# A change to a kernel

A Trainium2 kernel in raw Bass. Each change is traced through the code before it is run; then its result is given, and at the end why.

## The inputs

From the reference program:

~~~python
D_MODEL = 1024
BATCH = 1
SEQ = 256
DEPTH = 1
CHUNK = 64
N_MEM = 256
SB_HEADS = 8
SB_HEAD_DIM = 64
SB_WIDTH = SB_HEADS * SB_HEAD_DIM
SB_BLOCK = 128
CONV_CH = 256
CONV_WIDTH = 31
SSM_CH = 256
SSM_GROUP = 16
SSM_GROUPS = SSM_CH // SSM_GROUP
SSM_STATE = 64
MIX_WIDTH = SB_WIDTH + CONV_CH + SSM_CH
IN_PROJ = 3 * SB_WIDTH + 2 * CONV_CH + SSM_CH
XA_HEADS = 4
XA_HEAD_DIM = D_MODEL // XA_HEADS
XA_WIDTH = XA_HEADS * XA_HEAD_DIM
FFN_HIDDEN = ((int(math.ceil(8 * D_MODEL / 3)) + 255) // 256) * 256
EPS = 1e-6
DEPTH_2 = 2
GRID_W = 64
QBLOCK = 128
NORM_EPS = 1e-6
ROPE_THETA = 10000.0
NEG_INF = -1e30
MLA_HEADS = 8
MLA_Q_RANK = 384
MLA_KV_RANK = 256
MLA_NOPE = 64
MLA_ROPE = 32
MLA_V = 64
DIL_PAIRS = ((128, 1), (512, 4), (2048, 16))
DIL_HALF = 64
DIL_SLOTS = 4
DIL_GROUPS = len(DIL_PAIRS)
DIL_HEADS = DIL_SLOTS * DIL_GROUPS
DIL_HEAD_DIM = 64
GQA_HEADS = 16
GQA_KV_HEADS = 4
GQA_HEAD_DIM = 64
FFN_HIDDEN_2 = -(-8 * D_MODEL // (3 * 256)) * 256
def setup_inputs(seed=0):
    out = dict(first_inputs(seed))
    for name, value in second_inputs(seed + 1).items():
        if name != "x":
            out[name + "_2"] = value
    return out
def setup_inputs(seed=0):
    import zlib
    import numpy as np
    out = dict(_drawn_inputs(seed))
    spreads = {}
    factors = {'norm_mix_g': 2.799,
     'sb_q_norm_g': 8.0,
     'sb_k_norm_g': 8.0,
     'conv_ln_g': 5.487,
     'conv_ln_b': 5.408,
     'ssm_lam_re': 8.0,
     'branch_norm_g': 3.388,
     'norm_xa_g': 8.0,
     'norm_mem_g': 8.0,
     'xa_q_norm_g': 8.0,
     'xa_k_norm_g': 8.0,
     'norm_ffn_g': 4.391,
     'mix_norm_ab_2': 8.0,
     'mla_q_norm_2': 8.0,
     'mla_kv_norm_2': 8.0,
     'mix_norm_c_2': 8.0,
     'gqa_q_norm_2': 8.0,
     'gqa_k_norm_2': 8.0,
     'ffn_norm_2': 3.854,
     'final_norm_2': 2.837}
    for name, (base, spread) in spreads.items():
        noise = np.random.default_rng([zlib.crc32(name.encode()), seed]).standard_normal(out[name].shape)
        drawn = base * np.exp(spread * noise) if base else spread * noise
        out[name] = __import__('jax').numpy.asarray(drawn.astype(out[name].dtype))
    for name, factor in factors.items():
        out[name] = (out[name] * factor).astype(out[name].dtype)
    return out
~~~

## The kernel

This version passes the check below. Parts that the changes do not touch are left out, as marked.

~~~python
import math
from contextlib import ExitStack
import concourse.bass as bass
from concourse import mybir
F32 = mybir.dt.float32
F32R = mybir.dt.float32r
ALU = mybir.AluOpType
ACT = mybir.ActivationFunctionType
AX = mybir.AxisListType
P = 128
T = 256
TT = T // P
D = 1024
KC = D // P
# ... lines 15 to 18 left out
SLOTS = 3
LN_EXP_TABLES = "natural_log_exp_and_others"
VECTORS = [
# ... lines 22 to 28 left out
ROW = {}
_r = 0
for _n, _k in VECTORS:
    ROW[_n] = _r
    _r += _k
ROWS = _r
# ... lines 35 to 41 left out
        self.pieces = []
# ... lines 43 to 45 left out
        self.bank = {}
# ... lines 47 to 49 left out
        self.tiles = 0
# ... lines 51 to 56 left out
    def tile(self, name, idx, engine, ends=None, bank=None):
        self.tile_no[name, idx] = self.tiles
        self.bank_no[name, idx] = len(self.ring)
        self.bank[name, idx] = len(self.ring) % 4 if bank is None else bank
# ... lines 61 to 95 left out
def make_plan():
# ... lines 97 to 129 left out
    p.tile("lat", 0, "act")
    p.tile("lat", 1, "act", ("ab", "lat", 0))
    p.tile("lat", 2, "act")
    p.tile("lat", 3, "act", ("ab", "lat", 1))
    p.tile("lat", 4, "act")
    p.tile("lat", 5, "dve", ("ab", "lat", 2))
# ... lines 136 to 163 left out
    p.splits = [s for s in p.splits if s[0] < len(p.pieces)]
    p.split_no = {s: n for n, s in enumerate(p.splits)}
# ... lines 166 to 173 stand in the diff
    names += [("xq", h, 1) for h in range(4)]
    names += [("norm", 3, 0), ("norm", 4, 0), ("lat", 0, 2), ("lat", 1, 1), ("norm", 5, 0), ("norm", 6, 0)]
    names += [("g", j, 1) for j in G_ORDER]
    names += [("norm", 7, 0)]
    no, group, at = {}, {}, 0
    for n, (name, idx, k) in enumerate(names):
# ... lines 180 to 230 left out
def build(nc, ins, out, consts, const_at, early_consts):
    plan = make_plan()
    stat_no, group_no = make_stats()
    pieces = plan.pieces
    ctx = ExitStack()
    with ctx:
        def sb(name, shape, dt=F32):
            return ctx.enter_context(nc.sbuf_tensor(name, shape, dt))
        def sem(name):
            return ctx.enter_context(nc.semaphore(name))
        bank = [ctx.enter_context(nc.psum_tensor(f"bank{i}", [P, 512], F32)) for i in range(8)]
# ... lines 242 to 244 left out
        xT = sb("xT", [P, KC, T])
        act_hi = sb("act_hi", [P, KC, T], F32R)
        act_lo = sb("act_lo", [P, KC, T], F32R)
        mem_pair = sb("mem_pair", [P, 2, KC, T], F32R)
        mem_hi, mem_lo = mem_pair[:, 0], mem_pair[:, 1]
        cst = sb("cst", [P, early_consts])
        ones = sb("ones", [P, P])
        negones = sb("negones", [P, P])
        eps = sb("eps", [P, 1])
        col = sb("col", [P, ROWS])
        log_dt = sb("log_dt", [P, 16])
        tap = sb("tap", [P, 62])
        qscale = sb("qscale", [P, 4])
        sq = sb("sq", [P, 2, 512])
        rms = sb("rms", [P, 2, 512])
        hf = sb("hf", [P, 2, 512])
# ... lines 261 to 281 left out
        ident, blocks, negtri, seen = (const(n) for n in ("ident", "blocks", "negtri", "seen"))
# ... lines 283 to 287 left out
        x_tok = room(TT, D, at=0)
        m_tok = room(TT, D)
        rows = room(P, at=after_kv)
        tap_rows = room(P)
# ... lines 292 to 298 left out
        gate = room(2, T)
# ... lines 300 to 309 left out
        o_sb = room(4, T)
# ... lines 311 to 332 left out
        lat = room(6, T, at=0)
# ... lines 334 to 352 left out
        final_gain = room(D)
        y_tok = room(TT, D)
        hid_hi, hid_lo = act_hi[:, 0:2, :], act_lo[:, 0:2, :]
        x_rms = sb("x_rms", [P, T])
        x_eps = sb("x_eps", [P, T])
# ... lines 358 to 366 stand in the diff
        s_split_hi = sem("weights_hi_ready"); s_split_lo = sem("weights_lo_ready")
        tile_done = sem("tile_done")
        ev = {"act": sem("tile_evacuated_act"), "dve": sem("tile_evacuated_dve")}
        act_step = sem("act_step"); dve_step = sem("dve_step"); pool_step = sem("pool_step")
        s_tr = sem("transposed"); s_trev = sem("transposes_evacuated")
        s_sq = sem("squares_ready"); s_ss = sem("squares_summed")
        s_rms = sem("rms_ready")
        s_hf = sem("normed_ready"); s_hhi = sem("act_hi_ready"); s_h = sem("act_ready")
        s_res = sem("residual_ready")
        s_xsq = sem("x_squares_ready"); s_acc = sem("x_squares_added"); s_xss = sem("x_squares_summed")
        s_xhi = sem("x_hi_ready"); s_xlo = sem("x_lo_ready")
        s_colx = sem("x_rms_columns_out"); s_col = sem("x_rms_columns"); s_den = sem("mean_square_ready")
        ev["res"] = s_res
        s_gate_e = sem("gate_exp_ready"); s_gate = sem("gate_scaled"); s_up = sem("up_scaled"); s_hsum = sem("hidden_halves_added"); s_act = sem("gate_activated"); s_ff = sem("hidden_ready")
        s_ffhi = sem("hidden_hi_ready"); s_fflo = sem("hidden_lo_ready")
        s_coef = sem("ssm_coef"); s_angle = sem("ssm_angle")
        s_bc_nat = sem("ssm_matrices_laid"); s_bcT = sem("ssm_matrices_transposed"); s_bc_ev = sem("ssm_matrices_ready")
        s_bu = sem("bu_done"); s_bu_ev = sem("bu_evacuated"); s_bu_free = sem("bu_used")
        s_state = sem("states_ready"); s_yq = sem("ssm_y_done"); s_y = sem("ssm_y_ready")
        s_z = sem("sb_scores"); s_ln = sem("sb_log1p"); s_l = sem("sb_softplus"); s_incl = sem("sb_sums")
        s_w = sem("sb_weights"); s_sbo = sem("sb_out"); s_sbev = sem("sb_out_evacuated")
        s_rotr = sem("rotations_ready"); s_conv_in = sem("conv_in_ready"); s_diag = sem("conv_diagonals_ready")
        s_cv = sem("conv_taps_done"); s_cvp = sem("conv_parts_out"); s_cvs = sem("conv_parts_summed")
        s_cvy = sem("conv_evacuated")
        s_conv = sem("conv_step"); s_conv_pe = sem("conv_products"); s_conv_act = sem("conv_act")
# ... lines 392 to 401 left out
        def ring_bank(name, idx):
            return bank[plan.bank[name, idx]]
        def tile_value(name, idx):
            return plan.tile_no[name, idx] + 1
        def evac_wait(eng, name, idx):
            who, n = plan.evac[name, idx]
            eng.wait_ge(ev[who], n)
        def split_value(g, h):
            return plan.split_no[g, h] + 1
# ... lines 411 to 422 left out
        def half_words(g):
            kc, n = piece_shape(pieces[g]) if not str(pieces[g][0]).startswith("ffn") else (8, 256)
            return kc * n // 2
        def weights(name):
            g = plan.piece_no[name]
            kc, n = piece_shape(name)
            return [w[g % SLOTS][:, 0:kc * n].rearrange("p (c n) -> p c n", c=kc) for w in (whi, wlo)]
        SQ = {k: v for k, v in group_no.items()}
# ... lines 431 to 437 stand in the diff
                                                + [("g", j) for j in G_ORDER])}
        BRANCH_TILES = ((4, 6), (6, 8), (0, 2), (2, 4))
        LAT_TILES = ((0, 2), (2, 3), (3, 5))
        RES = {2: 0, 3: 1, 4: 2, 5: 3, 6: 4, 7: 5}
        XT = {n: KC * k for n, k in RES.items()}
        CONV_CENTRED, CONV_NORMED, CONV_OUT = 1, 2, 3
        SLOT_A, SLOT_B = 0, 1
        NORM_GAIN = {0: ROW["norm_mix_g"], 1: ROW["norm_mem_g"], 2: ROW["norm_xa_g"], 3: ROW["norm_ffn_g"],
                     4: ROW["mix_norm_ab_2"], 5: ROW["ffn_norm_2"], 6: ROW["mix_norm_c_2"],
                     7: ROW["ffn_norm_2"] + 8}
        FFN_WEIGHTS = [(ins["ffn_w_in"][0], ins["ffn_w_out"][0]),
                       (ins["ffn_w_in_2"][0], ins["ffn_w_out_2"][0]),
                       (ins["ffn_w_in_2"][1], ins["ffn_w_out_2"][1])]
        XA_UNITS = [(h, (2 * h, 2 * h + 2)) for h in range(4)]
        MLA_UNITS = [(4 + h // 2, (h // 2, h // 2 + 1)) if h % 2 else None for h in range(8)]
        OHI = {no: no + 1 for no in range(8)} | {("dil", k): 9 + k for k in range(2)} | {no: no + 3 for no in range(8, 16)}
        XA_BANKS = (7, 2, 6, 7)
# ... lines 455 to 461 stand in the diff
            return bank[a % 2 if a < 12 else a % 4]
        def bu_bank(s):
            return {0: 5, 1: 6}.get(s, 4)
        conv_banks = (bank[7], bank[6])
        def lat_flat(a, b):
            return lat[:, a:b, :].rearrange("p c t -> p (c t)")
# ... lines 468 to 474 stand in the diff
                return ev["dve"], plan.evac[name, 2 * idx + 1][1]
            if name == "g":
                return ev["dve"], (plan.evac["gq", 2 * idx + 1] if idx < 4 else plan.evac["gk", 1])[1]
            if name == "ln":
                return s_conv, CONV_NORMED
            if name == "branch":
                return s_hf, HF["branch", 0] + {1: 1, 2: 2, 0: 4}[idx]
            return s_hf, HF["lat", 0] + (2 if idx == 0 else 3)
        block = ctx.enter_context(nc.Block())
        @block.sync
        def _(sp):
            def dst(g, kc, n):
                return raw[g % SLOTS][:, 0:kc * n].rearrange("p (c n) -> p c n", c=kc)
            def slot_free(g):
                if g >= SLOTS:
                    sp.wait_ge(s_split_lo, max(split_value(g - SLOTS, 0), split_value(g - SLOTS, 1)))
# ... lines 491 to 496 left out
            def load(name):
                g = plan.piece_no[name]
                kc, n = piece_shape(name)
                slot_free(g)
                landed = s_landed[g % SLOTS]
                kind, j = name[0], name[-1]
                if kind == "w_in":
                    src = columns(ins["w_in"][0], kc, W_IN[name[1]] + 256 * j, n)
                elif kind == "ab":
                    src = columns(ins["w_in_ab_2"][0], kc, AB[name[1]] + 256 * j, n)
                elif kind == "uq":
                    src = ins["mla_w_uq_2"][0].rearrange("(c p) h d -> p c (h d)", p=P)[:, :, 384 * j:384 * j + n]
                elif kind == "ukv":
                    src = ins["mla_w_ukv_2"][0].rearrange("(c p) h d -> p c (h d)", p=P)
                elif kind == "gq":
                    w = ins["gqa_w_q_2"][0].rearrange("(c p) (h d) -> p c h d", p=P, d=64)
                    for r in range(2):
                        for half in range(2):
                            head = 8 * (j // 2) + 4 * half + 2 * (j % 2) + r
                            sp.dma_start(dst(g, kc, n)[:, :, 128 * r + 64 * half:128 * r + 64 * half + 64],
                                         w[:, :, head, :]).then_inc(landed, 16)
                    return
                elif kind == "gqa_wo":
                    w = ins["gqa_w_o_2"][0].rearrange("(g k r d) n -> k d g r n", g=2, k=2, r=4, d=64)
                    for half in range(2):
                        for pair in range(2):
                            sp.dma_start(dst(g, kc, n)[64 * half:64 * half + 64, 4 * pair:4 * pair + 4, :],
                                         w[half, :, pair, :, 256 * j:256 * j + n]).then_inc(landed, 16)
                    return
                else:
                    src = columns(ins[PLAIN[kind]][0], kc, 256 * j, n)
                sp.dma_start(dst(g, kc, n), src).then_inc(landed, 16)
            def load_ffn(f):
                w_in, w_out = FFN_WEIGHTS[f]
                gates = w_in.rearrange("(c p) n -> p c n", p=P)
                base = plan.ffn_piece[f]
                def chunk(i, steady):
                    for k in range(3):
                        g = base + k
                        if steady:
                            v1 = max(split_value(g + 3, 0), split_value(g + 3, 1))
                            v2 = max(split_value(g + 6, 0), split_value(g + 6, 1))
                            if isinstance(i, int):
                                sp.wait_ge(s_split_lo, max(split_value(g + 3 * i - 3, 0), split_value(g + 3 * i - 3, 1)))
                            else:
                                sp.wait_ge(s_split_lo, (i - 2) * (v2 - v1) + v1)
                        else:
                            slot_free(g)
                        landed = s_landed[g % SLOTS]
                        if k < 2:
                            to = raw[g % SLOTS][:, :].rearrange("p (c h n) -> p c h n", c=KC, h=2)
                            for half in range(2):
                                sp.dma_start(to[:, :, half, :],
                                             gates[:, :, bass.ds(i * 256 + half * HIDDEN + k * 128, 128)]).then_inc(landed, 16)
                        else:
                            to = raw[g % SLOTS][:, :].rearrange("p (j n) -> p j n", j=2)
                            sp.dma_start(to, w_out[bass.ds(i * 256, 256), :].rearrange("(j p) n -> p j n", p=P))\
                              .then_inc(landed, 16)
                chunk(0, False)
# ... lines 556 to 564 stand in the diff
                    for half in range(2):
                        sp.dma_start(rows[r0:r0 + 1, 64 * half:64 * half + 64], v[0:1, :]).then_inc(s_rows, 16)
                else:
                    flat = v if len(v.shape) == 1 else (v.rearrange("a n -> (a n)") if len(v.shape) == 2
# ... lines 569 to 575 stand in the diff
                        done.add(f)
                        load_ffn(f)
                else:
                    load(name)
            by_token = out[0].rearrange("(t p) d -> p t d", p=P)
            sp.wait_ge(s_fine, 2)
            sp.dma_start(by_token[:, 0, :], y_tok[:, 0, :]).then_inc(s_store, 16)
            for half in range(2):
                sp.wait_ge(s_fine, 3 + half)
                at_ = slice(512 * half, 512 * half + 512)
                sp.dma_start(by_token[:, 1, at_], y_tok[:, 1, at_]).then_inc(s_store, 16)
            sp.wait_ge(s_store, 48)
        @block.gpsimd
        def _(pool):
            pool.memset(ones[:], 1.0).then_inc(pool_step, 1)
            pool.memset(negones[:], -1.0).then_inc(pool_step, 1)
# ... lines 592 to 597 stand in the diff
                pool.dma_start(c_raw[:, k, :, :], ins[n][0].rearrange("(a g) h q -> (g h) a q", a=2)).then_inc(s_bc, 16)
            pool.dma_start(pw2, ins["conv_pw2_w"][0].rearrange("(c p) n -> p c n", p=P)).then_inc(s_wsmall, 16)
            pool.dma_start(glu, ins["ssm_glu_w"][0].rearrange("(c p) n -> p c n", p=P)).then_inc(s_wsmall, 16)
            def add_squares(n):
# ... lines 602 to 606 left out
                pool.tensor_tensor(x_sum[:], hf[:, 0, :], hf[:, 1, :], ALU.add).then_inc(s_acc, 1)
                for j in range(2):
                    pool.wait_ge(s_xsq, at_ + 3 + j)
                    pool.wait_ge(s_acc, at_ + 1 + j)
                    pool.tensor_tensor(x_sum[:], x_sum[:], hf[:, j, :], ALU.add).then_inc(s_acc, 1)
# ... lines 612 to 615 left out
            pool.dma_start(late, consts[:, early_consts:]).then_inc(s_late, 16)
            for n in range(4, 8):
                add_squares(n)
            pool.dma_start(final_gain, ins["final_norm_2"].rearrange("(a n) -> a n", a=1).to_broadcast([P, D])).then_inc(s_gain, 16)
        @block.scalar
        def _(act):
# ... lines 622 to 626 left out
            def split(g, h):
                landed, free = split_waits(g, h)
                if free is not None:
                    act.wait_ge(tile_done, free)
                act.wait_ge(s_landed[g % SLOTS], landed)
                n = half_words(g)
                act.activation(whi[g % SLOTS][:, h * n:h * n + n], raw[g % SLOTS][:, h * n:h * n + n], ACT.Copy)\
                   .then_inc(s_split_hi, 1)
            def after(name, idx):
                for g, h in plan.ends[name, idx]:
                    if g < len(pieces):
                        split(g, h)
            def tile_in(name, idx):
                act.wait_ge(tile_done, tile_value(name, idx))
                return ring_bank(name, idx)
# ... lines 642 to 646 left out
            def squares(stat, number, src, width):
                n = SQ[stat] + number
                if n >= 2:
                    act.wait_ge(s_ss, n - 1)
                act.activation(sq[:, n % 2, 0:width], src, ACT.Square).then_inc(s_sq, 1)
            def x_high(n, m):
                g_ = NORM_GAIN[n] + m
                act.wait_ge(s_res, XT[n] + m + 1)
                act.activation(mem_hi[:, m, :], xT[:, m, :], ACT.Copy, scale=col[:, g_:g_ + 1]).then_inc(s_xhi, 1)
            def x_rms_of(n):
# ... lines 657 to 662 left out
                act.activation(r, ss, ACT.Ln, scale=1.0 / D, bias=eps[:, 0:1]).then_inc(s_rms, 1)
                act.wait_ge(s_rms, 2 * k + 1)
                act.activation(x_rms[:], r, ACT.Exp, scale=-0.5).then_inc(s_rms, 1)
            def x_rms_columns(n):
                k = 1 if n == 4 else 2
                act.wait_ge(s_col, k)
                act.activation(x_rms_col[:], bank[3 + 2 * k][:, 0:4].rearrange("p (t k) -> p t k", t=2), ACT.Copy).then_inc(s_colx, 1)
                act.wait_ge(s_colx, k)
            def rms_from(stat, width=T):
                n = stat_no[stat]
                act.wait_ge(s_den, DEN[stat] + 1)
                r = rms[:, n % 2, 0:width]
                act.activation(r, r, ACT.Ln).then_inc(s_rms, 1)
                act.wait_ge(s_rms, 2 * n + 1)
# ... lines 677 to 683 stand in the diff
                    act.wait_ge(*release)
                r = rms[:, n % 2, 0:width]
# ... lines 686 to 724 stand in the diff
                return act.activation(dst, dst, ACT.Exp, scale=-1.0)
# ... lines 726 to 739 stand in the diff
            act.activation(sin_, angle, ACT.Sin).then_inc(s_angle, 1)
            act.activation(half_sin, angle, ACT.Sin, scale=0.5).then_inc(s_angle, 1)
# ... lines 742 to 756 stand in the diff
                    act.wait_ge(s_rotr, 2)
                if s >= 2:
                    act.wait_ge(s_bu_free, s // 2)
                act.activation(bu[:, s % 2, :, :], bank[bu_bank(s)][:].rearrange("p (r t) -> p r t", r=2), ACT.Copy)\
                   .then_inc(s_bu_ev, 1)
            def qk_squares(j):
                for k, n in enumerate("qk"):
                    b = tile_in(n, j)
# ... lines 765 to 774 left out
            def conv_part_out():
                act.wait_ge(s_cv, 2)
                act.activation(conv_part, conv_banks[1][:], ACT.Copy).then_inc(s_cvp, 1)
# ... lines 778 to 900 left out
            def attend(first, count, probs_, probsT_, out_units, started=None, ahead=None):
                for i in range(count + 3):
# ... lines 903 to 906 left out
                    if i < count:
# ... lines 908 to 911 left out
                        for t in range(TT):
                            e = act.activation(probs_[:, a % 2, t, :], score_bank(a)[:, t * T:t * T + T], ACT.Exp,
                                               bias=nmax[:, a, t:t + 1], accum_out=rsum[:, a, t:t + 1])
# ... lines 915 to 927 left out
            def unit_out(act, unit, a):
                no, tiles = unit
# ... lines 930 to 995 left out
                b = tile_in("lat", i)
# ... lines 997 to 1070 left out
            def attend_pairs(first, pairs):
                for i in range(pairs + 3):
# ... lines 1073 to 1077 left out
                    for half in range(2):
                        a = first + 2 * i + half
                        if i < pairs:
# ... lines 1081 to 1083 left out
                            for t in range(TT):
                                e = act.activation(gprobs[:, a % 4, t, :], score_bank(a)[:, t * T:t * T + T], ACT.Exp,
                                                   bias=nmax[:, a, t:t + 1], accum_out=rsum[:, a, t:t + 1])
# ... lines 1087 to 1105 left out
            for t in range(TT):
                for half in range(2):
                    act.wait_ge(s_fin, 2 * t + half + 1)
                    act.activation(sq[:, half, :], bank[4 + 2 * t + half][:], ACT.Square,
                                   accum_out=final_sums[:, t, half:half + 1]).then_inc(s_mean, 1)
# ... lines 1111 to 1119 left out
        def _(dve):
# ... lines 1121 to 1127 left out
            def split(g, h):
                dve.wait_ge(s_split_hi, split_value(g, h))
                n = half_words(g)
                at_ = slice(h * n, h * n + n)
                dve.tensor_tensor(wlo[g % SLOTS][:, at_], raw[g % SLOTS][:, at_],
                                  whi[g % SLOTS][:, at_].bitcast(F32), ALU.subtract).then_inc(s_split_lo, 1)
            def after(name, idx):
                for g, h in plan.ends[name, idx]:
                    if g < len(pieces):
                        split(g, h)
            def scaled(dst, src, gain, stat, at_=0):
                r = rms[:, stat % 2, at_:at_ + T]
                return dve.scalar_tensor_tensor(dst, src, gain, r, ALU.mult, ALU.mult)
            def rms_wait(stat):
                dve.wait_ge(s_rms, 2 * stat_no[stat] + 2)
            def lower(hi, lo, k, number, width=512):
                dve.wait_ge(s_hhi, number + 1)
                dve.tensor_tensor(lo, hf[:, k % 2, 0:width], hi.bitcast(F32), ALU.subtract).then_inc(s_h, 1)
            def hf_free(what, k):
# ... lines 1147 to 1177 stand in the diff
            (dt_, lrdt, angle, mag, sin_, half_sin, cos_, ar, ai, den, fr, fi, t0, t1, turns, wr, wi) = \
                (ssm_col[:, k, :] for k in range(17))
            lr = col[:, ROW["ssm_lam_re"]:ROW["ssm_lam_re"] + 8]
            li = col[:, ROW["ssm_lam_im"]:ROW["ssm_lam_im"] + 8]
# ... lines 1182 to 1194 left out
            step(dve.tensor_scalar(t1, t0, 16.0, None, ALU.mult))
# ... lines 1196 to 1198 left out
                step(mul(phase[:, w], x.unsqueeze(2).to_broadcast([P, 8, 16]), steps16))
            reduce(phase, phase_tmp)
# ... lines 1201 to 1215 stand in the diff
            step(mul(t1, li, li))
            step(dve.tensor_tensor(den, t0, t1, ALU.add))
# ... lines 1218 to 1223 left out
            step(mul(fi, ai, lr))
            step(mul(t1, t0, li))
            step(dve.tensor_tensor(fi, fi, t1, ALU.subtract))
# ... lines 1227 to 1232 stand in the diff
            fib = fi.unsqueeze(2).to_broadcast([P, 8, 16])
            for k, (x0, x1, op) in enumerate(((0, 1, ALU.subtract), (1, 0, ALU.add))):
                a, b = (prod[0][:, 0, 128 * i:128 * i + 128].rearrange("p (s h) -> p s h", s=8) for i in range(2))
# ... lines 1236 to 1245 left out
            dve.wait_ge(ev["act"], plan.evac["ca", 1][1])
            mul(conv_in[:, :, 30:30 + T], conv_y, gate).then_inc(s_conv_in, 1)
# ... lines 1248 to 1251 left out
            def qk_norm(j):
                rms_wait(("qk", j))
                for k, n in enumerate("qk"):
                    gain = qscale[:, 0:1] if k == 0 else col[:, ROW["sb_k_norm_g"]:ROW["sb_k_norm_g"] + 1]
                    scaled(qkn[:, j, k, :], ring_bank(n, j)[:, 0:T], gain, stat_no["qk", j], k * T)\
                        .then_inc(ev["dve"], 1)
# ... lines 1258 to 1536 left out
            def lat_norm(k):
                a, b = LAT_TILES[k]
                stat = ("lat", 0) if k < 2 else ("lat", 1)
# ... lines 1540 to 1552 left out
            dve.wait_ge(tile_done, tile_value("lat", 5))
# ... lines 1554 to 1622 left out
            def g_scaled(i):
# ... lines 1624 to 1626 left out
                gain = qscale[:, 3:4] if j < 4 else col[:, ROW["gqa_k_norm_2"]:ROW["gqa_k_norm_2"] + 1]
# ... lines 1628 to 1682 left out
        def _(pe):
            def three(dst, w, a, start, stop, **kw):
                pe.matmul(dst, w[0], a[0], start=start, stop=False, **kw)
                pe.matmul(dst, w[0], a[1], start=False, stop=False, **kw)
                return pe.matmul(dst, w[1], a[0], start=False, stop=stop, **kw)
# ... lines 1688 to 1695 left out
            def project(name, idx, piece, c0, act=None, rows=P, cols=P, h_first=None, x_first=None, needs=(), hooks={}):
                b = claim(name, idx, piece)
                kc, _ = piece_shape(piece)
                hi, lo = weights(piece)
                a_hi, a_lo = act or (act_hi, act_lo)
                for k in range(kc):
                    if h_first is not None and k % 2 == 0:
                        pe.wait_ge(s_h, h_first + k // 2 + 1)
                    if x_first is not None:
                        pe.wait_ge(s_xlo, XT[x_first] + k + 1)
                    if k in hooks:
                        hooks[k]()
                    for tile, value in needs:
                        if tile == k:
                            pe.wait_ge(s_olo, value)
                    last = three(b[0:cols, 0:T], (hi[:, k, c0:c0 + cols], lo[:, k, c0:c0 + cols]),
                                 (a_hi[:, k, :], a_lo[:, k, :]), k == 0, k == kc - 1)
                last.then_inc(tile_done, 1)
            def project_abreast(n, tiles):
                views = []
                for name, idx, piece, c0 in tiles:
                    b = claim(name, idx, piece)
                    hi, lo = weights(piece)
# ... lines 1719 to 1730 left out
            def project_tokens(name, idx, piece, t, act=None, h_first=None, hooks={}):
                b = claim(name, idx, piece)
                kc, n = piece_shape(piece)
                hi, lo = weights(piece)
# ... lines 1735 to 1742 left out
                last.then_inc(tile_done, 1)
            def plain(dst, w, a, start=True, stop=True):
                return pe.matmul(dst, w, a, start=start, stop=stop, skip_group_check=True)
            def sum_squares(stat, number, dst, tiles, first, last, matrix=None, claimed=False):
# ... lines 1747 to 1749 left out
                if first and number == 0 and k and not claimed:
                    pe.wait_ge(s_rms, 2 * k - 1)
# ... lines 1752 to 1757 left out
            def norm_sums(n, number, dst=None):
                sum_squares(("norm", n), number, dst if dst is not None else bank[4][:, 0:T], 2,
                            number == 0, number == 3)
            def norm_sum(n):
                pe.wait_ge(s_acc, 4 * (n - 2) + 4)
                pe.wait_ge(s_rms, 2 * stat_no["norm", n] - 1)
                plain(bank[5 if n == 6 else 4][:, 0:T], ones[:], x_sum[:, 0:T]).then_inc(s_xss, 1)
# ... lines 1765 to 1803 stand in the diff
                    for a in range(2):
                        pe.transpose(bank[5][:, (2 * k + a) * P:(2 * k + a) * P + P],
                                     b_nat[:, k, 4 * a:4 * a + 4, :].rearrange("p s c -> p (s c)"), ident)
                        last = pe.transpose(bank[6][:, (2 * k + a) * P:(2 * k + a) * P + P],
                                            c_nat[:, k, a, :, :].rearrange("p g q -> p (g q)"), ident)
# ... lines 1809 to 1846 left out
                pe.wait_ge(s_cvp, 1)
                plain(conv_banks[0][:], ident2[:, 32:32 + P], conv_part, False, True).then_inc(s_cvs, 1)
# ... lines 1849 to 1855 stand in the diff
                if j == 1:
                    ssm_matrices()
# ... lines 1858 to 1910 left out
            def side_work(h, slot):
# ... lines 1912 to 1919 left out
                if (h, slot) == (5, SLOT_B):
                    pe.wait_ge(s_wsmall, 32)
                    pe.wait_ge(s_rms, 2 * stat_no["ln", 0] + 1)
# ... lines 1923 to 1931 left out
                if (h, slot) == (7, SLOT_A):
                    pe.wait_ge(s_sq, SQ["branch", 1] + 1)
                    gated(0)
                if (h, slot) == (7, SLOT_B):
                    pe.wait_ge(s_ssm, 1)
                    sum_squares(("branch", 1), 0, bank[4][:, 0:T], 2, True, True)
            scores_of(0)
            for h in range(8):
# ... lines 1940 to 1946 stand in the diff
                kv_tile(2 * h + 1)
                side_work(h, SLOT_B)
# ... lines 1949 to 1954 left out
                if h < 3:
                    pe.wait_ge(s_rms, 2 * stat_no["xk", h] + 1)
# ... lines 1957 to 2302 left out
_INS = [
# ... lines 2304 to 2311 left out
def make_program(nc, shapes):
    table, const_at, early = constant_table()
    ins = {n: nc.dram_tensor(f"in_{n}_dram", shapes[n], F32, kind="ExternalInput").ap() for n in _INS}
    consts = nc.dram_tensor("consts_dram", table.shape, F32, kind="ExternalInput").ap()
# ... lines 2316 to 2328 left out
~~~

## The check

Each version is built for the chip and then run in the instruction-level simulator with its race detector on. The run must end, and the outputs must be finite and agree with the reference within bounds. A version can fail by a data race, a semaphore race, a deadlock, NaN or inf, wrong values, a read of memory that it has not written, or a refusal by the build. The simulator fills memory that was never written with NaN and refuses most reads of bytes that still belong to an earlier tile.

## Change 1, to the kernel above

~~~diff
--- before.py
+++ after.py
@@ -166,8 +166,7 @@
     assert len(p.split_no) == 2 * len(p.pieces)
     return p
 def make_stats():
-    names = [("norm", 0, 4), ("norm", 1, 4)]
-    names += [("qk", j, 1) for j in range(4)]
+    names = [("qk", j, 1) for j in range(4)]
     names += [("xk", h, 1) for h in range(4)]
     names += [("ln", 0, 1), ("branch", 1, 1), ("branch", 2, 1), ("branch", 0, 2)]
     names += [("norm", 2, 0)]
@@ -358,9 +357,15 @@
         x_rms_col = sb("x_rms_col", [P, 2, 2])
         final_sums, final_scale = sb("final_sums", [P, TT, 2]), sb("final_scale", [P, TT, 1])
         x_sum = sb("x_sum", [P, 512])
+        tok_sums, tok_scale = sb("tok_sums", [P, 2, TT]), sb("tok_scale", [P, 2, TT])
+        mix_gain = sb("mix_gain", [P, KC])
         nmax = sb("nmax", [P, 32, 2])
         rsum = sb("rsum", [P, 32, 2])
-        s_x = sem("x_landed"); s_mem = sem("mem_landed"); s_cst = sem("consts_landed")
+        s_x = [sem(f"x_landed{t}") for t in range(TT)]; s_mem = sem("mem_landed"); s_cst = sem("consts_landed")
+        s_ident = sem("identity_landed"); s_mix = sem("mix_gain_landed")
+        s_toksq = sem("token_squares_summed"); s_tokln = sem("token_mean_log"); s_tokr = sem("token_scale_ready")
+        s_tok = [sem(f"tokens_scaled{t}") for t in range(TT)]
+        s_raw = sem("x_transposes_out"); s_nhi = sem("token_normed_hi"); s_nlo = sem("token_normed_lo")
         s_rows = sem("rows_landed"); s_bc = sem("ssm_matrices_landed"); s_wsmall = sem("small_weights_landed")
         s_late = sem("late_consts_landed")
         s_landed = [sem(f"piece_landed{i}") for i in range(SLOTS)]
@@ -431,7 +436,7 @@
         def split_waits(g, h):
             return dma_count[g], plan.free_at[g - SLOTS, h] if g >= SLOTS else None
         HF, count = {}, 0
-        for what, idx, k in ([("norm", 0, 4), ("norm", 1, 4), ("branch", 0, 4), ("lat", 0, 3)]):
+        for what, idx, k in ([("branch", 0, 4), ("lat", 0, 3)]):
             HF[what, idx] = count
             count += k
         DEN = {stat: k for k, stat in enumerate([("xq", h) for h in range(4)] + [("lat", 0), ("lat", 1)]
@@ -455,7 +460,8 @@
         DIL_BANKS = (2, 7, 0)
         def turned_bank(a):
             return bank[3 + a % 2 if a < 4 else 4 - a % 2]
-        ROW_DMAS = 2 + sum(2 if k == 1 else 1 for _, k in VECTORS)
+        ROW_DMAS = 1 + sum(2 if k == 1 else 1 for _, k in VECTORS)
+        TR_RAW, TR_X, TR_ROWS, TR_MEM = 1, 5, 13, 14
         def score_bank(a):
             if a < 4:
                 return bank[XA_BANKS[a]]
@@ -468,7 +474,7 @@
         def stat_release(n):
             name, idx = next(k for k, v in stat_no.items() if v == n)
             if name == "norm":
-                return (s_hf, HF[name, idx] + 4) if idx < 2 else (s_rms, 2 * n + 2)
+                return s_rms, 2 * n + 2
             if name == "qk":
                 return ev["dve"], plan.evac["k", idx][1]
             if name in ("xk", "xq"):
@@ -556,9 +562,11 @@
                 chunk(1, True)
                 with sp.Fori(2, CHUNKS) as i:
                     chunk(i, True)
-            sp.dma_start(x_tok, ins["x"][0].rearrange("(t p) d -> p t d", p=P)).then_inc(s_x, 16)
-            load(pieces[0])
-            for name, k in VECTORS:
+            for t in range(TT):
+                sp.dma_start(x_tok[:, t, :], ins["x"][0, t * P:t * P + P, :]).then_inc(s_x[t], 16)
+            for g in range(SLOTS):
+                load(pieces[g])
+            for name, k in VECTORS[1:]:
                 r0 = ROW[name]
                 v = ins[name]
                 if k == 1:
@@ -569,7 +577,7 @@
                                                         else v.rearrange("a g q -> (a g q)"))
                     sp.dma_start(rows[r0:r0 + k, :], flat.rearrange("(r p) -> r p", p=P)).then_inc(s_rows, 16)
             done = set()
-            for name in pieces[1:]:
+            for name in pieces[SLOTS:]:
                 if str(name[0]).startswith("ffn"):
                     f = int(name[0][3:])
                     if f not in done:
@@ -592,6 +600,8 @@
             pool.memset(eps[:], EPS).then_inc(pool_step, 1)
             pool.memset(conv_in, 0.0).then_inc(pool_step, 1)
             pool.memset(b_nat, 0.0).then_inc(pool_step, 1)
+            pool.wait_ge(s_x[1], 16)
+            pool.dma_start(m_tok, ins["mem"][0].rearrange("(t p) d -> p t d", p=P)).then_inc(s_mem, 16)
             for k, n in enumerate(("ssm_b_re", "ssm_b_im")):
                 pool.dma_start(b_raw[:, k, :, :], ins[n][0].rearrange("(s g) q h -> (g q) s h", g=2)).then_inc(s_bc, 16)
             for k, n in enumerate(("ssm_c_re", "ssm_c_im")):
@@ -677,7 +687,7 @@
                 act.activation(r, r, ACT.Exp, scale=-0.5).then_inc(s_rms, 1)
             def rms_of(stat, src, count, width=T):
                 n = stat_no[stat]
-                groups = {"norm": 4, "branch": 2 if stat[1] == 0 else 1, "lat": 2 if stat[1] == 0 else 1}.get(stat[0], 1)
+                groups = {"branch": 2 if stat[1] == 0 else 1, "lat": 2 if stat[1] == 0 else 1}.get(stat[0], 1)
                 act.wait_ge(s_ss, SQ[stat] + groups)
                 if n >= 2:
                     release = stat_release(n - 2)
@@ -686,39 +696,42 @@
                 act.activation(r, src, ACT.Ln, scale=1.0 / count, bias=eps[:, 0:1]).then_inc(s_rms, 1)
                 act.wait_ge(s_rms, 2 * n + 1)
                 act.activation(r, r, ACT.Exp, scale=-0.5).then_inc(s_rms, 1)
-            def norm_hi(n):
-                hi = (act_hi, mem_hi)[n]
-                for j in range(4):
-                    act.wait_ge(s_hf, HF["norm", n] + j + 1)
-                    act.activation(hi[:, 2 * j:2 * j + 2, :], hf[:, j % 2, :].rearrange("p (c t) -> p c t", c=2),
-                                   ACT.Copy).then_inc(s_hhi, 1)
-            act.dma_start(cst[:], consts[:, 0:early_consts]).then_inc(s_cst, 16)
-            act.dma_start(m_tok, ins["mem"][0].rearrange("(t p) d -> p t d", p=P)).then_inc(s_mem, 16)
+            def token_scale(which, tok, landed):
+                for t in range(TT):
+                    act.wait_ge(*landed[t])
+                    act.activation((rms, o_sb)[t].rearrange("p a n -> p (a n)"), tok[:, t, :], ACT.Square,
+                                   accum_out=tok_sums[:, which, t:t + 1]).then_inc(s_toksq, 1)
+                act.wait_ge(s_toksq, 2 * which + 2)
+                act.activation(tok_scale[:, which, :], tok_sums[:, which, :], ACT.Ln, scale=1.0 / D, bias=eps[:, 0:1])\
+                   .then_inc(s_tokln, 1)
+                act.wait_ge(s_tokln, which + 1)
+                act.activation(tok_scale[:, which, :], tok_scale[:, which, :], ACT.Exp, scale=-0.5).then_inc(s_tokr, 1)
+                act.wait_ge(s_tokr, which + 1)
+            def normed_high(which, c):
+                hi, gain = (act_hi, mem_hi)[which], (mix_gain, col[:, ROW["norm_mem_g"]:ROW["norm_mem_g"] + KC])[which]
+                act.wait_ge(s_tr, (TR_X, TR_MEM)[which] + c + 1)
+                act.activation(hi[:, c, :], bank[4 + c % 4][:, (c // 4) * T:(c // 4) * T + T], ACT.Copy,
+                               scale=gain[:, c:c + 1]).then_inc(s_nhi, 1)
+            act.dma_start(rows[0:KC, :], ins["norm_mix_g"].rearrange("a n -> (a n)").rearrange("(r p) -> r p", p=P)).then_inc(s_mix, 16)
+            act.dma_start(cst[:, 0:P], consts[:, 0:P]).then_inc(s_ident, 16)
+            act.dma_start(cst[:, P:], consts[:, P:early_consts]).then_inc(s_cst, 16)
             act.dma_start(tap_rows[0:62, :], ins["conv_dw_w"][0].rearrange("j (c p) -> (j c) p", p=P)).then_inc(s_rows, 16)
             act.dma_start(log_dt[:], ins["ssm_log_dt"][0:1, :].to_broadcast([P, 16])).then_inc(s_rows, 16)
             act.preload_act_table_set(LN_EXP_TABLES)
             act.wait_ge(pool_step, 5)
-            for j in range(4):
-                act.wait_ge(s_tr, j + 1)
-                act.activation(xT[:, 2 * j:2 * j + 2, :], bank[j][:].rearrange("p (c t) -> p c t", c=2), ACT.Copy)\
-                   .then_inc(s_trev, 1)
-            for j in range(4):
-                if j == 0:
-                    act.wait_ge(s_trev, 4)
-                squares(("norm", 0), j, xT[:, 2 * j:2 * j + 2, :].rearrange("p c t -> p (c t)"), 512)
-            split(0, 0)
-            split(0, 1)
-            rms_of(("norm", 0), bank[3][:, 0:T], D)
-            act.wait_ge(s_tr, 9)
-            act.activation(col[:], bank[2][:, 0:ROWS], ACT.Copy).then_inc(s_trev, 1)
-            act.activation(tap[:], bank[2][:, T:T + 62], ACT.Copy).then_inc(s_trev, 1)
-            norm_hi(0)
+            act.wait_ge(s_tr, 1)
+            act.activation(mix_gain[:], bank[4][:, 0:KC], ACT.Copy).then_inc(s_trev, 1)
+            token_scale(0, x_tok, [(s_x[t], 16) for t in range(TT)])
+            act.activation(sq.rearrange("p a n -> p (a n)"), x_tok[:, 1, :], ACT.Copy, scale=tok_scale[:, 0, 1:2])\
+               .then_inc(s_tok[1], 1)
+            act.wait_ge(s_trev, 1)
+            for h in range(2):
+                split(0, h)
+                for c in range(4 * h, 4 * h + 4):
+                    normed_high(0, c)
             for g in range(1, SLOTS):
                 split(g, 0)
                 split(g, 1)
-            for j in range(4):
-                squares(("norm", 1), j, bank[4 + j][:], 512)
-            rms_of(("norm", 1), bank[3][:, T:2 * T], D)
             def sigmoid(x, dst):
                 step(act.activation(dst, x, ACT.Exp, scale=-1.0))
                 step(act.activation(dst, dst, ACT.Ln, bias=1.0))
@@ -726,14 +739,24 @@
             def coef(k):
                 return ssm_col[:, k, :]
             dt_, lrdt, angle, mag, sin_, half_sin = (coef(k) for k in range(6))
-            act.wait_ge(s_trev, 6)
+            act.wait_ge(s_tr, TR_ROWS + 1)
+            act.activation(col[:], bank[3][:, 0:ROWS], ACT.Copy).then_inc(s_trev, 1)
+            act.activation(tap[:], bank[3][:, T:T + 62], ACT.Copy).then_inc(s_trev, 1)
             for g in range(2):
                 rws = slice(64 * g, 64 * g + 64)
                 last = act.activation(dt_[rws], log_dt[rws, :].rearrange("p (s g) -> p s g", g=2)[:, :, g], ACT.Exp)
             last.then_inc(s_angle, 1)
             for i in range(2):
                 evacuate("u", i, u[:, i, :])
-            norm_hi(1)
+            token_scale(1, m_tok, [(s_mem, 16)] * TT)
+            act.activation(m_tok[:, 1, :], m_tok[:, 1, :], ACT.Copy, scale=tok_scale[:, 1, 1:2]).then_inc(s_tok[1], 1)
+            for i in range(2):
+                b = tile_in("cb", i)
+                act.activation(gate[:, i, :], b[:, 0:T], ACT.Exp, scale=-1.0).then_inc(ev["act"], 1)
+                after("cb", i)
+            act.wait_ge(s_trev, 3)
+            for c in range(4):
+                normed_high(1, c)
             act.wait_ge(s_coef, 1)
             act.activation(mag, lrdt, ACT.Exp).then_inc(s_angle, 1)
             act.wait_ge(s_coef, 2)
@@ -742,15 +765,13 @@
             act.activation(turn_sin, phase, ACT.Sin).then_inc(s_angle, 1)
             act.activation(turn_cos, phase, ACT.Sin, scale=0.5).then_inc(s_angle, 1)
             act.preload_act_table_set(LN_EXP_TABLES)
-            for i in range(2):
-                b = tile_in("cb", i)
-                act.activation(gate[:, i, :], b[:, 0:T], ACT.Exp, scale=-1.0).then_inc(ev["act"], 1)
-                after("cb", i)
             evacuate("ca", 0, conv_y[:, 0, :])
             act.wait_ge(ev["act"], plan.evac["cb", 1][1])
             step(act.activation(gate, gate, ACT.Ln, bias=1.0))
             act.activation(gate, gate, ACT.Exp, scale=-1.0)
             evacuate("ca", 1, conv_y[:, 1, :])
+            for c in range(4, KC):
+                normed_high(1, c)
             def bu_out(s):
                 act.wait_ge(s_bu, s + 1)
                 if s == 0:
@@ -1147,31 +1168,30 @@
                 done = HF[what] + (k - 1 if k >= 2 else 0)
                 if done:
                     dve.wait_ge(s_h, done)
-            def norm(n, source):
-                hi, lo = ((act_hi, act_lo), (mem_hi, mem_lo))[n]
-                rms_wait(("norm", n))
-                def low(j):
-                    a, b = 2 * j, 2 * j + 2
-                    lower(hi[:, a:b, :].rearrange("p c t -> p (c t)"), lo[:, a:b, :].rearrange("p c t -> p (c t)"),
-                          j, HF["norm", n] + j)
-                for j in range(4):
-                    hf_free(("norm", n), j)
-                    for k in range(2):
-                        last = scaled(hf[:, j % 2, k * T:k * T + T], source(2 * j + k),
-                                      col[:, NORM_GAIN[n] + 2 * j + k:NORM_GAIN[n] + 2 * j + k + 1], stat_no["norm", n])
-                    last.then_inc(s_hf, 1)
-                    if j:
-                        low(j - 1)
-                low(3)
-            def x_tile(c):
-                return xT[:, c, :]
-            split(0, 0)
-            split(0, 1)
-            dve.wait_ge(s_trev, 6)
-            norm(0, x_tile)
+            def normed_low(which, c):
+                hi, lo = ((act_hi, act_lo), (mem_hi, mem_lo))[which]
+                gain = (mix_gain, col[:, ROW["norm_mem_g"]:ROW["norm_mem_g"] + KC])[which]
+                dve.wait_ge(s_nhi, KC * which + c + 1)
+                dve.scalar_tensor_tensor(lo[:, c, :], bank[4 + c % 4][:, (c // 4) * T:(c // 4) * T + T], gain[:, c:c + 1],
+                                         hi[:, c, :].bitcast(F32), ALU.mult, ALU.subtract).then_inc(s_nlo, 1)
+            def raw_out(j):
+                dve.wait_ge(s_tr, TR_RAW + j + 1)
+                dve.tensor_copy(xT[:, 2 * j:2 * j + 2, :], bank[j][:].rearrange("p (c t) -> p c t", c=2)).then_inc(s_raw, 1)
+            raw_out(0)
+            raw_out(1)
+            dve.wait_ge(s_tokr, 1)
+            dve.tensor_scalar(hf.rearrange("p a n -> p (a n)"), x_tok[:, 0, :], tok_scale[:, 0, 0:1], None, ALU.mult)\
+               .then_inc(s_tok[0], 1)
+            for h in range(2):
+                split(0, h)
+                for c in range(4 * h, 4 * h + 4):
+                    normed_low(0, c)
+            raw_out(2)
+            raw_out(3)
             for g in range(1, SLOTS):
                 split(g, 0)
                 split(g, 1)
+            dve.wait_ge(s_trev, 3)
             for at_, name, factor, width in ((0, "sb_q_norm_g", 0.125, 1), (1, "xa_q_norm_g", 1 / 16, 2),
                                              (3, "gqa_q_norm_2", 0.125, 1)):
                 step(dve.tensor_scalar(qscale[:, at_:at_ + width], col[:, ROW[name]:ROW[name] + width], factor, None, ALU.mult))
@@ -1201,15 +1221,18 @@
             dve.tensor_scalar(phase, phase, BOUND, -BOUND, ALU.min, ALU.max).then_inc(s_coef, 1)
             for i in range(2):
                 after("u", i)
-            norm(1, lambda c: bank[4 + c // 2][:, (c % 2) * T:(c % 2) * T + T])
+            dve.wait_ge(s_tokr, 2)
+            dve.tensor_scalar(m_tok[:, 0, :], m_tok[:, 0, :], tok_scale[:, 1, 0:1], None, ALU.mult).then_inc(s_tok[0], 1)
+            for i in range(2):
+                after("cb", i)
+            for c in range(4):
+                normed_low(1, c)
             dve.wait_ge(s_angle, 6)
             step(mul(turn_cos, turn_cos, turn_cos))
             dve.tensor_scalar(turn_cos, turn_cos, -2.0, 1.0, ALU.mult, ALU.add)
             step(mul(t0, half_sin, half_sin))
             dve.tensor_scalar(cos_, t0, -2.0, 1.0, ALU.mult, ALU.add).then_inc(s_coef, 1)
             dve.wait_ge(s_coef, 3)
-            for i in range(2):
-                after("cb", i)
             step(mul(ar, mag, cos_))
             step(mul(ai, mag, sin_))
             step(mul(t0, lr, lr))
@@ -1227,6 +1250,8 @@
             step(mul(fi, fi, den))
             for i in range(2):
                 after("ca", i)
+            for c in range(4, KC):
+                normed_low(1, c)
             dve.wait_ge(s_bc, 64)
             dve.wait_ge(pool_step, 5)
             frb = fr.unsqueeze(2).to_broadcast([P, 8, 16])
@@ -1765,39 +1790,54 @@
             def keep_clock(count, b=7):
                 for _ in range(count):
                     plain(bank[b][:, 0:P], ones[:], ones[:])
+            def token_transposes(tok, which, tiles):
+                for t in range(TT):
+                    pe.wait_ge(s_tok[t], which + 1)
+                for c in tiles:
+                    if c >= 4:
+                        pe.wait_ge(s_nlo, KC * which + c - 3)
+                    for t in range(TT):
+                        last = pe.transpose(bank[4 + c % 4][:, (c // 4) * T + t * P:(c // 4) * T + t * P + P],
+                                            tok[t][:, c * P:c * P + P], ident)
+                    last.then_inc(s_tr, 1)
+            pe.wait_ge(s_ident, 16)
+            pe.wait_ge(s_mix, 16)
+            pe.transpose(bank[4][:, 0:KC], rows[0:KC, :], ident[0:KC, 0:KC]).then_inc(s_tr, 1)
+            for t in range(TT):
+                pe.wait_ge(s_x[t], 16)
+                for c in range(KC):
+                    last = pe.transpose(bank[c // 2][:, (c % 2) * T + t * P:(c % 2) * T + t * P + P],
+                                        x_tok[:, t, c * P:c * P + P], ident)
+                    if t == TT - 1 and c % 2:
+                        last.then_inc(s_tr, 1)
+            pe.wait_ge(s_trev, 1)
+            x_scaled = [x.rearrange("p a n -> p (a n)") for x in (hf, sq)]
+            token_transposes(x_scaled, 0, range(4))
+            pe.wait_ge(pool_step, 5)
+            pe.wait_ge(s_raw, 2)
+            for c in range(KC):
+                if c % 4 == 0:
+                    pe.wait_ge(s_split_lo, split_value(0, c // 4))
+                pe.wait_ge(s_nlo, c + 1)
+                w = [x[:, c, :] for x in weights(("w_in", "u", 0))]
+                for i in range(2):
+                    last = three(ring_bank("u", i)[:, 0:T], [x[:, P * i:P * i + P] for x in w],
+                                 (act_hi[:, c, :], act_lo[:, c, :]), c == 0, c == KC - 1)
+                    if c == KC - 1:
+                        last.then_inc(tile_done, 1)
+                if c < 4:
+                    token_transposes(x_scaled, 0, (c + 4,))
+            pe.wait_ge(s_raw, 4)
             pe.wait_ge(s_cst, 16)
-            pe.wait_ge(s_x, 16)
-            for j in range(4):
-                for i in range(2):
-                    for t in range(TT):
-                        c = 2 * j + i
-                        last = pe.transpose(bank[j][:, i * T + t * P:i * T + t * P + P], x_tok[:, t, c * P:c * P + P], ident)
-                last.then_inc(s_tr, 1)
-            pe.wait_ge(s_mem, 16)
-            for j in range(4):
-                for i in range(2):
-                    for t in range(TT):
-                        c = 2 * j + i
-                        last = pe.transpose(bank[4 + j][:, i * T + t * P:i * T + t * P + P], m_tok[:, t, c * P:c * P + P], ident)
-                last.then_inc(s_tr, 1)
-            pe.wait_ge(pool_step, 5)
-            pe.wait_ge(s_trev, 4)
-            for j in range(4):
-                norm_sums(0, j, bank[3][:, 0:T])
             pe.wait_ge(s_rows, 16 * ROW_DMAS)
-            pe.transpose(bank[2][:, 0:ROWS], rows[0:ROWS, :], ident[0:ROWS, 0:ROWS])
-            pe.transpose(bank[2][:, T:T + 62], tap_rows[0:62, :], ident[0:62, 0:62]).then_inc(s_tr, 1)
-            for i in range(2):
-                project("u", i, ("w_in", "u", 0), P * i, h_first=HF["norm", 0] if i == 0 else None)
-                if i == 0:
-                    for j in range(4):
-                        norm_sums(1, j, bank[3][:, T:2 * T])
-            pe.wait_ge(s_trev, 6)
+            pe.transpose(bank[3][:, 0:ROWS], rows[0:ROWS, :], ident[0:ROWS, 0:ROWS])
+            pe.transpose(bank[3][:, T:T + 62], tap_rows[0:62, :], ident[0:62, 0:62]).then_inc(s_tr, 1)
             for n in ("cb", "ca"):
                 for i in range(2):
                     if (n, i) == ("cb", 1):
-                        pe.wait_ge(s_rms, 4)
+                        pe.wait_ge(s_trev, 3)
                     project(n, i, ("w_in", n, 0), P * i)
+                token_transposes([m_tok[:, t, :] for t in range(TT)], 1, range(4) if n == "cb" else range(4, KC))
             def ssm_matrices():
                 pe.wait_ge(s_bc_nat, 1)
                 for k in range(2):
@@ -1849,7 +1889,7 @@
             for j in range(4):
                 project("q", j, ("w_in", "q", j // 2), P * (j % 2))
                 if j == 1:
-                    pe.wait_ge(s_hf, HF["norm", 1] + 4)
+                    pe.wait_ge(s_nlo, 2 * KC)
                 if j:
                     sum_squares(("qk", j - 1), 0, bank[4][:], 2, True, True, blocks)
                 project("k", j, ("w_in", "k", j // 2), P * (j % 2))
@@ -1940,7 +1980,7 @@
                 if h < 7:
                     scores_of(h + 1)
                 if h == 0:
-                    pe.wait_ge(s_h, HF["norm", 1] + 4)
+                    pe.wait_ge(s_nlo, 2 * KC)
                 kv_tile(2 * h)
                 side_work(h, SLOT_A)
                 sums_of(h)
~~~

### Trace

1. Hunks in order.
- `make_stats`: drops ("norm",0), ("norm",1); every `stat_no` falls by 2, `SQ` by 8.
- New buffers `tok_sums`, `tok_scale`, `mix_gain`; `s_x` becomes a list; new `s_ident`, `s_mix`, `s_toksq`, `s_tokln`, `s_tokr`, `s_tok[t]`, `s_raw`, `s_nhi`, `s_nlo`.
- `HF` loses the norm entries; `ROW_DMAS` 2+ to 1+; `TR_RAW, TR_X, TR_ROWS, TR_MEM = 1, 5, 13, 14`; `stat_release` loses its `idx < 2` norm case and `groups` its norm entry.
- SP: x per token tile, three pieces first, `VECTORS[1:]`.
- Pool: loads `m_tok` after `s_x[1]`.
- ACT: `token_scale`, `normed_high`; DMAs of `rows[0:KC]` and split `cst`; `col`/`tap` from bank 3; "cb" block moved up.
- DVE: `normed_low`, `raw_out`, token scaling into `hf` and `m_tok`.
- PE: `token_transposes`, inline "u" projection, rows into bank 3, `s_nlo` waits.

2. Counts.
- `s_tr`: mix transpose 1; raw transposes 2..5 (at t=1, c=1,3,5,7); x-scaled c=0..7 give 6..13; rows 14; mem c=0..7 give 15..22. Waits: `raw_out(j)` 2+j, `normed_high(0,c)` 6+c, `TR_ROWS + 1` = 14, `normed_high(1,c)` 15+c. All match.
- `s_trev`: mix_gain 1, col 2, tap 3; waits use 1 and 3.
- `ROW_DMAS`: SP drops VECTORS[0] (one DMA if its k is 8), ACT keeps tap and log_dt: 2 + sum − 1 = 1 + sum. The list itself is left out; `rows[0:KC]` for `norm_mix_g` agrees with k=8.
- `s_nhi`/`s_nlo`: 8 per which; `normed_low` waits `8*which + c + 1`, PE waits `8*which + c - 3` for c≥4, which is the low of c−4, the earlier user of bank 4+c%4.

3. Does the start deadlock? DVE `raw_out(0,1)` need only PE. ACT `token_scale(0)` raises `s_tokr`; DVE raises `s_tok[0]`, ACT `s_tok[1]`; PE transposes c=0..3 (6..9). ACT `split(0,0)`, highs 0..3; DVE `split(0,0)`, lows 0..3; PE c=0 waits split and `s_nlo` 1, then transposes c=4 (needs `s_nlo` 1). c=3 transposes c=7. ACT `split(0,1)`, highs 4..7 follow. `s_raw` 4 comes after DVE lows 4..7. No cycle. Later: PE ("cb",1) waits `s_trev` 3, which ACT gives after `s_tr` 14. Mem transposes need `s_tok` 2, from ACT after "u" evacuation and DVE after `after("u")`; both precede in their streams. Mem c=4..7 wait `s_nlo` 9..12, given before `s_angle` 6. The chain closes.

4. PSUM banks. Bank 4 mix output is read by ACT, and PE waits `s_trev` 1 before overwriting it. "u" tiles use ring banks, 0 and 1 if they are first in the ring (plan lines left out); `pe.wait_ge(s_raw, 2)` frees them. Bank 3 rows wait `s_raw` 4. ACT high and DVE low on bank 4+c are serialised by `s_nhi`; high c+4 follows `s_tr`, which follows low c. Mem transposes c=0..3 overwrite banks 4..7 whose second halves DVE read in lows 4..7; PE waited `s_nlo` 8 at c=7. ("cb",1) into bank 3 waits for the col/tap copies. `rows[0:8]` is read again by the rows transpose; PE waited `s_mix` earlier.

5. `hf` and `sq`. `sq` is written by ACT after `s_tokr` 1, `hf` by DVE after `s_tokr` 1; PE reads after `s_tok[t]`. The next ACT write of `sq` is in `qk_squares(0)`, with no `s_ss` wait, but `tile_in("q",0)` waits a PE matmul issued after the transposes; the Trainium skill, PSUM page, states matmuls complete in program order, so `tile_done` covers those reads. `mix_gain`: ACT waits `s_trev` 1, DVE inherits through `s_nhi`.

6. `col` for `normed_high(1,c)`: `act.wait_ge(s_trev, 3)` closes it; DVE waits `s_trev` 3 too. `log_dt`: ACT waits `s_tr` 14, and PE waited `s_rows` before that transpose. The other constants: PE waits `s_cst` before `s_tr` 14; ACT and DVE inherit it through `s_tr` 14 and `s_trev` 3.

7. Dump targets in `token_scale`: `(rms, o_sb)[t]`, both [P,1024] flat (2×512, 4×256). Are repeated writes ordered? Which=0 writes `rms` and `o_sb` with `then_inc(s_toksq)`, and `act.wait_ge(s_toksq, 2)` completes them. Which=1 writes them again after that wait, and waits `s_toksq` 4. The next `rms` write, `rms_of(("qk",0))`, follows on ACT. Does `o_sb` share bytes with something live? It is a `room(4, T)` in the arena that continues from `rows = room(P, at=after_kv)`, `tap_rows`, `gate`; with no `at=` printed it lies beyond them, apart from `x_tok` at 0 and `m_tok`. Lines 292 to 298 and 300 to 309 are left out, so a restart there cannot be tested.

8. In-place scaling of `m_tok`. ACT squares `m_tok[:,0]` and `[:,1]`, waits `s_toksq` 4, then writes `m_tok[:,1]` after `s_tokr` 2; DVE writes `m_tok[:,0]` after `s_tokr` 2, behind the same wait. The pool DMA into `m_tok` is waited through `s_mem` by ACT, and PE through `s_tok`. `s_tok[t]` has one engine each; `s_tok[0]` 2 follows value 1 on DVE.

9. Removed waits. `pe.wait_ge(s_rms, 4)` guarded bank 3 sums, now absent. `stat_release` is called for n≥2 only; qk0 and qk1 now have n=0,1 and use `rms` slots last written by the dump in step 7, already complete. `sum_squares` for ("qk",0) has k=0 and skips `s_rms`; its bank 4 was last read by low(1,4), and `pe.wait_ge(s_nlo, 2 * KC)` at j==1 precedes it. `hf_free` for ("branch",0): done = 0 for k<2, so no wait; the prior accesses to `hf` are the DVE write and PE transposes, far earlier, and the branch writer waits on rms values that descend from later PE work. `s_hhi`, `s_h`, `s_hf` counts derive from `HF`; any literal offsets would sit in lines left out.

10. Moved "cb" block on ACT. `gate` Exp now precedes the Sin activations; it runs under the Ln/Exp set as before the Sin switch, and `act.wait_ge(ev["act"], plan.evac["cb", 1][1])` still precedes the Ln. The `ev["act"]` order u, cb, ca is unchanged. The split order on DVE (u, cb, ca) matches ACT. The inline "u" skips `claim`; it waits both halves of piece 0 itself and adds two `tile_done` increments, the same count as before.

11. Legality and values. `normed_low` has one PSUM tensor input, an SBUF pointer scalar and an SBUF second input, all from partition 0; writes to PSUM are fp32 transposes only. The 8-row transpose gives [128,8], column c holding gains 128c..128c+127, matching `hi[:, c, :]`. Scale is exp(−0.5·ln(sum/1024+eps)) per token partition, applied before the transpose; lo = y·g − hi. `xT` holds raw x from `raw_out`. Space grows by under 100 bytes per partition, nine semaphores.

12. Weighing. No printed line shows a fault. The riskiest new accesses are the reuse of banks 4..7 between ACT, DVE and PE, closed for tiles c≥4 by `pe.wait_ge(s_nlo, KC * which + c - 3)`, and the dump into `o_sb`, whose placement is partly left out. The forecast is a pass, with a data race in the unseen layout as the next most likely outcome.

Verdict before the run: it passes the check (chance of passing: 66 in 100).

### Result

The version passed the check.

## Why change 1 passed

A near version failed with a data race:

~~~text
PsumBankConflict: PSUM bank conflict (core 0): Activation READ(bank4) and the earlier PE WRITE(bank4) both use PSUM bank 4, partitions 0-31, and nothing orders them: the earlier instruction is PE instruction #21 and engine Activation is only synchronized with PE instructions through #19.
Prior Instruction I-4005 :  PE Matmult out=[dt.float32@bank4_set+384:[[512, 128], [1, 128]]] in=[dt.float32@cst_set:[[690, 128], [1, 128]], dt.float32@sq_set+128:[[1024, 128], [1, 128]]] start_tensor_calc=True stop_tensor_calc=True is_transpose=True tile_size=(128, 128) tile_position=(0, 0)  update:S[transposed]++1
[cut]
~~~

From that version to this one (the hunks that bear on the fault; 5 others are left out):

~~~diff
--- before.py
+++ after.py
@@ -711,5 +711,5 @@
                 hi, gain = (act_hi, mem_hi)[which], (mix_gain, col[:, ROW["norm_mem_g"]:ROW["norm_mem_g"] + KC])[which]
                 act.wait_ge(s_tr, (TR_X, TR_MEM)[which] + c + 1)
-                act.activation(hi[:, c, :], bank[4 + c // 2][:, (c % 2) * T:(c % 2) * T + T], ACT.Copy,
+                act.activation(hi[:, c, :], bank[4 + c % 4][:, (c // 4) * T:(c // 4) * T + T], ACT.Copy,
                                scale=gain[:, c:c + 1]).then_inc(s_nhi, 1)
             act.dma_start(rows[0:KC, :], ins["norm_mix_g"].rearrange("a n -> (a n)").rearrange("(r p) -> r p", p=P)).then_inc(s_mix, 16)
@@ -1171,5 +1173,5 @@
                 gain = (mix_gain, col[:, ROW["norm_mem_g"]:ROW["norm_mem_g"] + KC])[which]
                 dve.wait_ge(s_nhi, KC * which + c + 1)
-                dve.scalar_tensor_tensor(lo[:, c, :], bank[4 + c // 2][:, (c % 2) * T:(c % 2) * T + T], gain[:, c:c + 1],
+                dve.scalar_tensor_tensor(lo[:, c, :], bank[4 + c % 4][:, (c // 4) * T:(c // 4) * T + T], gain[:, c:c + 1],
                                          hi[:, c, :].bitcast(F32), ALU.mult, ALU.subtract).then_inc(s_nlo, 1)
             def raw_out(j):
@@ -1787,10 +1791,12 @@
                 for _ in range(count):
                     plain(bank[b][:, 0:P], ones[:], ones[:])
-            def token_transposes(tok, which):
+            def token_transposes(tok, which, tiles):
                 for t in range(TT):
                     pe.wait_ge(s_tok[t], which + 1)
-                for c in range(KC):
+                for c in tiles:
+                    if c >= 4:
+                        pe.wait_ge(s_nlo, KC * which + c - 3)
                     for t in range(TT):
-                        last = pe.transpose(bank[4 + c // 2][:, (c % 2) * T + t * P:(c % 2) * T + t * P + P],
+                        last = pe.transpose(bank[4 + c % 4][:, (c // 4) * T + t * P:(c // 4) * T + t * P + P],
                                             tok[t][:, c * P:c * P + P], ident)
                     last.then_inc(s_tr, 1)
@@ -1806,5 +1812,6 @@
                         last.then_inc(s_tr, 1)
             pe.wait_ge(s_trev, 1)
-            token_transposes([x.rearrange("p a n -> p (a n)") for x in (hf, sq)], 0)
+            x_scaled = [x.rearrange("p a n -> p (a n)") for x in (hf, sq)]
+            token_transposes(x_scaled, 0, range(4))
             pe.wait_ge(pool_step, 5)
             pe.wait_ge(s_raw, 2)
@@ -1819,4 +1826,6 @@
                     if c == KC - 1:
                         last.then_inc(tile_done, 1)
+                if c < 4:
+                    token_transposes(x_scaled, 0, (c + 4,))
             pe.wait_ge(s_raw, 4)
             pe.wait_ge(s_cst, 16)
~~~

The tightest place is banks 4 to 7, which TensorE fills with transposes while ScalarE and VectorE read finished tiles. The Trainium skill, page "PSUM — Partial Sum Buffer", states that two engines in one bank and quadrant at once collide even on disjoint columns. The message applies the same rule.

The near version used `bank[4 + c // 2]`, so tiles 0 and 1 shared bank 4. The write named is `bank4_set+384` from `sq_set+128`: c=1, t=1, since 256 + 128 = 384. Counting one gain transpose and 16 raw ones, c=0 ends at #19 and c=1 at #21. The reader is cut off in the message. It is likely `normed_high(0, 0)`, which waits for `s_tr` 6, raised by #19, and reads columns 0 to 255.

This version uses `bank[4 + c % 4]`, so tiles 0 to 3 each have their own bank. Tile c+4 re-enters a bank only after `pe.wait_ge(s_nlo, KC * which + c - 3)`, the count of `normed_low` for the bank's earlier tile. That low waits on `s_nhi`, so ScalarE's read is complete too. `token_transposes(x_scaled, 0, (c + 4,))` issues these tiles after that point. The new banks without that wait: not run. The simulator pass settles nothing about the chip.

The trace in hindsight. The forecast was right. Step 4 decided it, with the `s_nlo` count of step 2, and step 12 named the wait that guards the reuse of banks 4 to 7 by tiles c≥4. The trace did not state that `c % 4` is what keeps neighbouring tiles out of one bank.

Step 11 is false in "writes to PSUM are fp32 transposes only": the inline "u" loop of the change also writes PSUM, with matmuls. It is also false in "nine semaphores": there are eleven more (a second `s_x`, `s_ident`, `s_mix`, `s_toksq`, `s_tokln`, `s_tokr`, two `s_tok`, `s_raw`, `s_nhi`, `s_nlo`).

Steps 2 (`VECTORS`), 4 (ring banks of "u" and "cb"), 5 (`qk_squares`), 7 (place of `o_sb`) and 9 (literal offsets) rested on left-out lines. The pass settles those doubts for the check.

To carry over. When TensorE writes several tiles into PSUM while another engine reads finished ones, map each tile to its bank and quadrants and check that no later write enters a bank and quadrant until every read of that bank and quadrant is complete, unless the reads still to come wait for that write too; disjoint columns of one bank and quadrant do not separate them.
